# Reordering of the HGRN2 level steps on the scalar and vector engines, and new hand-off of the product PSUM pairs in the post-norms

A Trainium2 kernel in raw Bass, reviewed for correctness before it was run.

## The reference

~~~python
import math
import jax, jax.numpy as jnp
from jax import lax
import numpy as np
D_MODEL = 1024
BATCH = 1
SEQ = 256
DEPTH = 1
CHUNK = 64
RET_HEADS = 4
RET_HEAD_DIM = D_MODEL // 8
RET_WIDTH = RET_HEADS * RET_HEAD_DIM
POOL_WINDOWS = (2, 4, 8, 16)
POOL_GROUPS = len(POOL_WINDOWS)
POOL_GROUP_DIM = D_MODEL // 8
POOL_WIDTH = POOL_GROUPS * POOL_GROUP_DIM
MIX_WIDTH = RET_WIDTH + POOL_WIDTH
IN_WIDTH = 4 * RET_WIDTH + POOL_WIDTH
D_FF = ((8 * D_MODEL // 3 + 127) // 128) * 128
CONV_WIDTH = 3
ROPE_BASE = 10000.0
LN_EPS = 1e-5
RMS_EPS = 1e-6
DEEPNORM_ALPHA = (2.0 * DEPTH) ** 0.25
DEEPNORM_BETA = (8.0 * DEPTH) ** -0.25
def _layernorm(x, g, b):
    xf = x.astype(jnp.float32)
    mu = jnp.mean(xf, axis=-1, keepdims=True)
    var = jnp.mean(jnp.square(xf - mu), axis=-1, keepdims=True)
    y = (xf - mu) * lax.rsqrt(var + LN_EPS) * g.astype(jnp.float32) + b.astype(jnp.float32)
    return y.astype(x.dtype)
def _rope(t):
    s, dh = t.shape[1], t.shape[-1]
    inv_freq = ROPE_BASE ** (-jnp.arange(0, dh, 2, dtype=jnp.float32) / dh)
    ang = jnp.arange(s, dtype=jnp.float32)[:, None] * inv_freq[None, :]
    cos = jnp.cos(ang)[None, :, None, :]
    sin = jnp.sin(ang)[None, :, None, :]
    tf = t.astype(jnp.float32)
    t1, t2 = tf[..., : dh // 2], tf[..., dh // 2:]
    return jnp.concatenate([t1 * cos - t2 * sin, t1 * sin + t2 * cos], axis=-1)
def _retention(q, k, v):
    b, s, h, dh = q.shape
    nc = s // CHUNK
    log_gamma = jnp.log(1.0 - 2.0 ** (-5.0 - jnp.arange(h, dtype=jnp.float32)))
    idx = jnp.arange(CHUNK, dtype=jnp.float32)
    inner_decay = jnp.exp(log_gamma[:, None, None] * jnp.abs(idx[:, None] - idx[None, :]))
    q_decay = jnp.exp(log_gamma[None, :] * (idx[:, None] + 1.0))
    k_decay = jnp.exp(log_gamma[None, :] * (CHUNK - 1.0 - idx[:, None]))
    chunk_decay = jnp.exp(log_gamma * CHUNK)
    qc = q.reshape(b, nc, CHUNK, h, dh)
    kc = k.reshape(b, nc, CHUNK, h, dh)
    vc = v.reshape(b, nc, CHUNK, h, dh)
    scores = jnp.einsum('bnihd,bnjhd->bnhij', qc, kc) * inner_decay[None, None]
    inner = jnp.einsum('bnhij,bnjhe->bnihe', scores, vc)
    def step(state, inp):
        q_n, k_n, v_n = inp
        cross = jnp.einsum('bihd,bhde->bihe', q_n * q_decay[None, :, :, None], state)
        new_state = state * chunk_decay[None, :, None, None] + jnp.einsum(
            'bjhd,bjhe->bhde', k_n * k_decay[None, :, :, None], v_n)
        return new_state, cross
    state0 = jnp.zeros((b, h, dh, dh), jnp.float32)
    xs = (jnp.moveaxis(qc, 1, 0), jnp.moveaxis(kc, 1, 0), jnp.moveaxis(vc, 1, 0))
    _, cross = lax.scan(step, state0, xs)
    out = inner + jnp.moveaxis(cross, 0, 1)
    return out.reshape(b, s, h, dh)
def _pool_mixer(p, w_pool, pool_scale):
    b, s, _ = p.shape
    pf = p.astype(jnp.float32).reshape(b, s, POOL_GROUPS, POOL_GROUP_DIM)
    cs = jnp.cumsum(pf, axis=1)
    pos = jnp.arange(1, s + 1, dtype=jnp.float32)
    outs = []
    for gi, w in enumerate(POOL_WINDOWS):
        c = cs[:, :, gi]
        prev = jnp.pad(c, ((0, 0), (w, 0), (0, 0)))[:, :s]
        mean = (c - prev) / jnp.minimum(pos, float(w))[None, :, None]
        outs.append(mean - pf[:, :, gi])
    pooled = jnp.stack(outs, axis=2).astype(p.dtype)
    y = jnp.einsum('bsgc,gcd->bsgd', pooled, w_pool).reshape(b, s, POOL_WIDTH)
    return y * pool_scale
def _conv_ffn(x, w_up, conv_w, conv_b, w_down):
    s = x.shape[1]
    u = x @ w_up
    val, gate = u[..., :D_FF], u[..., D_FF:]
    gp = jnp.pad(gate, ((0, 0), (CONV_WIDTH - 1, 0), (0, 0)))
    h = conv_b + sum(gp[:, j:j + s] * conv_w[j] for j in range(CONV_WIDTH))
    return (jax.nn.silu(h) * val) @ w_down
def first_inputs(seed: int = 0) -> dict:
    key = jax.random.key(seed)
    ks = jax.random.split(key, 20)
    f32 = jnp.float32
    L = DEPTH
    x = jax.random.normal(ks[0], (BATCH, SEQ, D_MODEL), f32)
    sd = D_MODEL ** -0.5
    w_qk = jax.random.normal(ks[1], (L, D_MODEL, 2 * RET_WIDTH), f32) * sd
    w_v = jax.random.normal(ks[2], (L, D_MODEL, RET_WIDTH), f32) * sd * DEEPNORM_BETA
    w_g = jax.random.normal(ks[3], (L, D_MODEL, RET_WIDTH), f32) * sd
    w_p = jax.random.normal(ks[4], (L, D_MODEL, POOL_WIDTH), f32) * sd * DEEPNORM_BETA
    w_in = jnp.concatenate([w_qk, w_v, w_g, w_p], axis=-1)
    w_pool = jax.random.normal(ks[5], (L, POOL_GROUPS, POOL_GROUP_DIM, POOL_GROUP_DIM), f32) * POOL_GROUP_DIM ** -0.5
    pool_scale = 1.0 + 0.1 * jax.random.normal(ks[6], (L, POOL_WIDTH), f32)
    w_out = jax.random.normal(ks[7], (L, MIX_WIDTH, D_MODEL), f32) * MIX_WIDTH ** -0.5 * DEEPNORM_BETA
    ln1_g = 1.0 + 0.05 * jax.random.normal(ks[8], (L, D_MODEL), f32)
    ln1_b = 0.02 * jax.random.normal(ks[9], (L, D_MODEL), f32)
    w_up = jax.random.normal(ks[10], (L, D_MODEL, 2 * D_FF), f32) * sd * DEEPNORM_BETA
    conv_w = jax.random.normal(ks[11], (L, CONV_WIDTH, D_FF), f32) * CONV_WIDTH ** -0.5
    conv_b = 0.02 * jax.random.normal(ks[12], (L, D_FF), f32)
    w_down = jax.random.normal(ks[13], (L, D_FF, D_MODEL), f32) * D_FF ** -0.5 * DEEPNORM_BETA
    ln2_g = 1.0 + 0.05 * jax.random.normal(ks[14], (L, D_MODEL), f32)
    ln2_b = 0.02 * jax.random.normal(ks[15], (L, D_MODEL), f32)
    return {"x": x, "w_in": w_in, "w_pool": w_pool, "pool_scale": pool_scale, "w_out": w_out,
            "ln1_g": ln1_g, "ln1_b": ln1_b, "w_up": w_up, "conv_w": conv_w, "conv_b": conv_b,
            "w_down": w_down, "ln2_g": ln2_g, "ln2_b": ln2_b}
def first_block(x, w_in, w_pool, pool_scale, w_out, ln1_g, ln1_b, w_up, conv_w, conv_b,
              w_down, ln2_g, ln2_b):
    b, s, _ = x.shape
    for l in range(DEPTH):
        proj = x @ w_in[l]
        q, k, v, g, p = jnp.split(proj, [RET_WIDTH, 2 * RET_WIDTH, 3 * RET_WIDTH, 4 * RET_WIDTH], axis=-1)
        q = _rope(q.reshape(b, s, RET_HEADS, RET_HEAD_DIM))
        k = _rope(k.reshape(b, s, RET_HEADS, RET_HEAD_DIM)) * (RET_HEAD_DIM ** -0.5)
        v = v.reshape(b, s, RET_HEADS, RET_HEAD_DIM).astype(jnp.float32)
        ret = _retention(q, k, v)
        ret = ret * lax.rsqrt(jnp.mean(jnp.square(ret), axis=-1, keepdims=True) + RMS_EPS)
        ret = ret.reshape(b, s, RET_WIDTH).astype(x.dtype) * jax.nn.silu(g)
        pool = _pool_mixer(p, w_pool[l], pool_scale[l])
        mix = jnp.concatenate([ret, pool], axis=-1) @ w_out[l]
        x = _layernorm(DEEPNORM_ALPHA * x + mix, ln1_g[l], ln1_b[l])
        ffn = _conv_ffn(x, w_up[l], conv_w[l], conv_b[l], w_down[l])
        x = _layernorm(DEEPNORM_ALPHA * x + ffn, ln2_g[l], ln2_b[l])
    return x
Q_BLOCK = 128
HG_HEADS = 8
HG_DK = 128
HG_DV = D_MODEL // HG_HEADS
HG_KW = HG_HEADS * HG_DK
HG_VW = HG_HEADS * HG_DV
FOX_HEADS = 8
FOX_DH = 128
FOX_W = FOX_HEADS * FOX_DH
MEM_LEN = 256
MEM_HEADS = 4
MEM_DH = D_MODEL // MEM_HEADS
D_FF_2 = 2816
N_BRANCH = 2
EPS = 1e-6
IN_SPLITS = [HG_KW, HG_KW, HG_VW, HG_VW, FOX_W, FOX_W, FOX_W, FOX_HEADS, N_BRANCH * D_MODEL]
IN_COLS = sum(IN_SPLITS)
IN_OFFSETS = list(np.cumsum(IN_SPLITS)[:-1])
def rmsnorm(x, g):
    x32 = x.astype(jnp.float32)
    y = x32 * lax.rsqrt(jnp.mean(x32 * x32, axis=-1, keepdims=True) + EPS)
    return (y * g.astype(jnp.float32)).astype(x.dtype)
def swiglu(h, w_in, w_down):
    gate, up = jnp.split(h @ w_in, 2, axis=-1)
    return (jax.nn.silu(gate) * up) @ w_down
def hgrn2_chunkwise(q, f_logit, inp, lb):
    B, S = q.shape[0], q.shape[1]
    n = S // CHUNK
    f = lb + (1.0 - lb) * jax.nn.sigmoid(f_logit.astype(jnp.float32))
    logf = jnp.log(f)
    k = 1.0 - f
    q = jax.nn.silu(q.astype(jnp.float32))
    inp = inp.astype(jnp.float32)
    def to_chunks(t):
        return t.reshape(B, n, CHUNK, t.shape[2], t.shape[3]).transpose(1, 0, 3, 2, 4)
    qc, kc, ic = to_chunks(q), to_chunks(k), to_chunks(inp)
    bc = jnp.cumsum(to_chunks(logf), axis=3)
    mask = jnp.tril(jnp.ones((CHUNK, CHUNK), dtype=bool))[:, :, None]
    def step(state, xs):
        qt, kt, it, bt = xs
        diff = bt[:, :, :, None, :] - bt[:, :, None, :, :]
        decay = jnp.exp(jnp.where(mask, diff, -jnp.inf))
        a = jnp.einsum('bhtd,bhsd,bhtsd->bhts', qt, kt, decay)
        o_intra = jnp.einsum('bhts,bhsv->bhtv', a, it)
        o_inter = jnp.einsum('bhtd,bhdv->bhtv', qt * jnp.exp(bt), state)
        b_last = bt[:, :, -1:, :]
        new_state = jnp.exp(b_last[:, :, 0, :])[..., None] * state + jnp.einsum(
            'bhsd,bhsv->bhdv', kt * jnp.exp(b_last - bt), it)
        return new_state, o_intra + o_inter
    s0 = jnp.zeros((B, q.shape[2], HG_DK, HG_DV), jnp.float32)
    _, o = lax.scan(step, s0, (qc, kc, ic, bc))
    return o.transpose(1, 0, 3, 2, 4).reshape(B, S, HG_VW)
def fox_attention(q, k, v, f_logit):
    B, S, H, dh = q.shape
    n_blk = S // Q_BLOCK
    scale = 1.0 / math.sqrt(dh)
    c = jnp.cumsum(jax.nn.log_sigmoid(f_logit.astype(jnp.float32)), axis=1).transpose(0, 2, 1)
    k32 = k.astype(jnp.float32)
    v32 = v.astype(jnp.float32)
    qb = q.astype(jnp.float32).reshape(B, n_blk, Q_BLOCK, H, dh).transpose(1, 0, 3, 2, 4)
    cb = c.reshape(B, H, n_blk, Q_BLOCK).transpose(2, 0, 1, 3)
    kpos = jnp.arange(S)
    def block(args):
        qi, ci, blk = args
        s = jnp.einsum('bhqd,bkhd->bhqk', qi, k32) * scale
        s = s + ci[..., None] - c[:, :, None, :]
        qpos = blk * Q_BLOCK + jnp.arange(Q_BLOCK)
        s = jnp.where(kpos[None, :] <= qpos[:, None], s, -jnp.inf)
        p = jax.nn.softmax(s, axis=-1)
        return jnp.einsum('bhqk,bkhd->bqhd', p, v32)
    o = lax.map(block, (qb, cb, jnp.arange(n_blk)))
    return o.transpose(1, 0, 2, 3, 4).reshape(B, S, H * dh)
def mem_cross_attention(h, mem_n, w_mq, w_mkv, w_mo):
    B, S, _ = h.shape
    q = (h @ w_mq).reshape(B, S, MEM_HEADS, MEM_DH).astype(jnp.float32)
    k, v = jnp.split(mem_n @ w_mkv, 2, axis=-1)
    k = k.reshape(B, MEM_LEN, MEM_HEADS, MEM_DH).astype(jnp.float32)
    v = v.reshape(B, MEM_LEN, MEM_HEADS, MEM_DH).astype(jnp.float32)
    s = jnp.einsum('bqhd,bkhd->bhqk', q, k) * (1.0 / math.sqrt(MEM_DH))
    p = jax.nn.softmax(s, axis=-1)
    o = jnp.einsum('bhqk,bkhd->bqhd', p, v).reshape(B, S, D_MODEL).astype(h.dtype)
    return o @ w_mo
def second_inputs(seed: int = 0) -> dict:
    key = jax.random.key(seed)
    ks = iter(jax.random.split(key, 40))
    f32 = jnp.float32
    def w(shape, fan_in):
        return jax.random.normal(next(ks), shape, f32) * (fan_in ** -0.5)
    def gain(shape):
        return 1.0 + 0.05 * jax.random.normal(next(ks), shape, f32)
    L, D = DEPTH, D_MODEL
    return {
        "x": jax.random.normal(next(ks), (BATCH, SEQ, D), f32),
        "mem": jax.random.normal(next(ks), (BATCH, MEM_LEN, D), f32),
        "ffn1_pre_g": gain((L, D)),
        "ffn1_w_in": w((L, D, 2 * D_FF_2), D),
        "ffn1_w_down": w((L, D_FF_2, D), D_FF_2),
        "ffn1_post_g": gain((L, D)),
        "mix_pre_g": gain((L, D)),
        "w_in": w((L, D, IN_COLS), D),
        "hg_lb_logits": 0.5 * jax.random.normal(next(ks), (L + 1, HG_HEADS, HG_DK), f32),
        "hg_norm_g": gain((L, HG_VW)),
        "fox_f_bias": 1.0 + 0.5 * jax.random.normal(next(ks), (L, FOX_HEADS), f32),
        "w_branch_a": w((L, HG_VW, D), HG_VW),
        "w_branch_b": w((L, FOX_W, D), FOX_W),
        "b_gate": 0.02 * jax.random.normal(next(ks), (L, N_BRANCH * D), f32),
        "w_out": w((L, D, D), D),
        "mix_post_g": gain((L, D)),
        "mem_pre_g": gain((L, D)),
        "mem_kv_g": gain((L, D)),
        "w_mq": w((L, D, D), D),
        "w_mkv": w((L, D, 2 * D), D),
        "w_mo": w((L, D, D), D),
        "mem_post_g": gain((L, D)),
        "ffn2_pre_g": gain((L, D)),
        "ffn2_w_in": w((L, D, 2 * D_FF_2), D),
        "ffn2_w_down": w((L, D_FF_2, D), D_FF_2),
        "ffn2_post_g": gain((L, D)),
    }
def second_block(x, mem, ffn1_pre_g, ffn1_w_in, ffn1_w_down, ffn1_post_g,
              mix_pre_g, w_in, hg_lb_logits, hg_norm_g, fox_f_bias,
              w_branch_a, w_branch_b, b_gate, w_out, mix_post_g,
              mem_pre_g, mem_kv_g, w_mq, w_mkv, w_mo, mem_post_g,
              ffn2_pre_g, ffn2_w_in, ffn2_w_down, ffn2_post_g):
    B, S, D = x.shape
    lb_all = jnp.cumsum(jax.nn.softmax(hg_lb_logits.astype(jnp.float32), axis=0), axis=0)
    for l in range(DEPTH):
        h = rmsnorm(x, ffn1_pre_g[l])
        x = x + 0.5 * rmsnorm(swiglu(h, ffn1_w_in[l], ffn1_w_down[l]), ffn1_post_g[l])
        h = rmsnorm(x, mix_pre_g[l])
        q_a, f_a, i_a, g_a, q_b, k_b, v_b, f_b, gates = jnp.split(h @ w_in[l], IN_OFFSETS, axis=-1)
        o_a = hgrn2_chunkwise(q_a.reshape(B, S, HG_HEADS, HG_DK),
                              f_a.reshape(B, S, HG_HEADS, HG_DK),
                              i_a.reshape(B, S, HG_HEADS, HG_DV), lb_all[l])
        o_a = rmsnorm(o_a.astype(x.dtype), hg_norm_g[l]) * jax.nn.silu(g_a)
        y_a = o_a @ w_branch_a[l]
        o_b = fox_attention(q_b.reshape(B, S, FOX_HEADS, FOX_DH),
                            k_b.reshape(B, S, FOX_HEADS, FOX_DH),
                            v_b.reshape(B, S, FOX_HEADS, FOX_DH),
                            f_b + fox_f_bias[l])
        y_b = o_b.astype(x.dtype) @ w_branch_b[l]
        gate = jax.nn.sigmoid((gates + b_gate[l]).astype(jnp.float32)).reshape(B, S, N_BRANCH, D)
        y = (gate[:, :, 0] * y_a.astype(jnp.float32) + gate[:, :, 1] * y_b.astype(jnp.float32)).astype(x.dtype)
        x = x + rmsnorm(y @ w_out[l], mix_post_g[l])
        h = rmsnorm(x, mem_pre_g[l])
        mem_n = rmsnorm(mem, mem_kv_g[l])
        x = x + rmsnorm(mem_cross_attention(h, mem_n, w_mq[l], w_mkv[l], w_mo[l]), mem_post_g[l])
        h = rmsnorm(x, ffn2_pre_g[l])
        x = x + 0.5 * rmsnorm(swiglu(h, ffn2_w_in[l], ffn2_w_down[l]), ffn2_post_g[l])
    return x
def setup_inputs(seed=0):
    out = dict(first_inputs(seed))
    for name, value in second_inputs(seed + 1).items():
        if name != "x":
            out[name + "_2"] = value
    return out
def reference(
    x, w_in, w_pool, pool_scale, w_out, ln1_g, ln1_b, w_up, conv_w, conv_b, w_down, ln2_g,
    ln2_b, mem_2, ffn1_pre_g_2, ffn1_w_in_2, ffn1_w_down_2, ffn1_post_g_2, mix_pre_g_2, w_in_2,
    hg_lb_logits_2, hg_norm_g_2, fox_f_bias_2, w_branch_a_2, w_branch_b_2, b_gate_2, w_out_2,
    mix_post_g_2, mem_pre_g_2, mem_kv_g_2, w_mq_2, w_mkv_2, w_mo_2, mem_post_g_2, ffn2_pre_g_2,
    ffn2_w_in_2, ffn2_w_down_2, ffn2_post_g_2,
):
    x = first_block(
        x, w_in, w_pool, pool_scale, w_out, ln1_g, ln1_b, w_up, conv_w, conv_b, w_down, ln2_g,
        ln2_b,
    )
    return second_block(
        x, mem_2, ffn1_pre_g_2, ffn1_w_in_2, ffn1_w_down_2, ffn1_post_g_2, mix_pre_g_2, w_in_2,
        hg_lb_logits_2, hg_norm_g_2, fox_f_bias_2, w_branch_a_2, w_branch_b_2, b_gate_2,
        w_out_2, mix_post_g_2, mem_pre_g_2, mem_kv_g_2, w_mq_2, w_mkv_2, w_mo_2, mem_post_g_2,
        ffn2_pre_g_2, ffn2_w_in_2, ffn2_w_down_2, ffn2_post_g_2,
    )
_drawn_inputs = setup_inputs
def setup_inputs(seed=0):
    import zlib
    import numpy as np
    out = dict(_drawn_inputs(seed))
    spreads = {}
    factors = {'conv_b': 8.0, 'b_gate_2': 8.0, 'ffn2_pre_g_2': 3.106, 'ffn2_post_g_2': 4.236}
    for name, (base, spread) in spreads.items():
        noise = np.random.default_rng([zlib.crc32(name.encode()), seed]).standard_normal(out[name].shape)
        drawn = base * np.exp(spread * noise) if base else spread * noise
        out[name] = __import__('jax').numpy.asarray(drawn.astype(out[name].dtype))
    for name, factor in factors.items():
        out[name] = (out[name] * factor).astype(out[name].dtype)
    return out
~~~

## The kernel before

This version passed the check below.

Parts that the change does not touch are left out, as marked.

~~~python
from contextlib import ExitStack
import numpy as np
import concourse.bass as bass
from concourse import mybir
ALU = mybir.AluOpType
ACT = mybir.ActivationFunctionType
F32 = mybir.dt.float32
F32R = mybir.dt.float32r
BF16 = mybir.dt.bfloat16
U8 = mybir.dt.uint8
AX_X = mybir.AxisListType.X
P = 128
S = 256
TT = S // P
D = 1024
KC = D // P
NB = 512
RH = 4
FF = 2816
FC = FF // P
FB = FF // 256
CHUNK = 64
WIDTHS = (2, 4, 8, 16)
HH = 8
HALF = HH // 2
MH = 4
ALPHA = 2.0 ** 0.25
LN_EPS, RMS_EPS = 1e-5, 1e-6
SLOTS = 6
LEAD = 3
WARM = (6, 4)
GSLOTS = 3
LEVELS = (1, 2, 4, 8, 16, 32, 64)
NEG = -1e30
GAINS = ("ln1_g", "ln1_b", "ln2_g", "ln2_b", "ffn1_post", "mix_pre", "hg_norm", "gate0",
         "gate1", "mem_kv", "mix_post", "mem_pre", "mem_post", "ffn2_post")
NORMS = ("ret0", "ret1", "ret2", "ret3", "ln1", "ln2", "ffn1_pre", "ffn1_post", "mix_pre", "hg",
         "mem_kv", "mix_post", "mem_pre", "mem_post", "ffn2_pre", "ffn2_post")
BLOCKS = (("win1", 5), ("wout1", 2), ("up1", FB), ("down1", 0), ("upA", FB), ("downA", 0),
          ("win2", 18), ("brA", 2), ("brB", 2), ("mk", 2), ("wout2", 2), ("mva", 1), ("mq", 2), ("mvb", 1), ("mo", 2),
          ("upB", FB), ("downB", 0))
WIN1 = (("q", 0), ("k", 512), ("p", 2048), ("v", 1024), ("g", 1536))
WIN2 = (("f", 1024), ("f", 1536), ("q", 0), ("q", 512), ("i", 2048), ("i", 2560),
        ("fq", 4096), ("fq", 4608), ("fk", 5120), ("fk", 5632), ("fv", 6144), ("fv", 6656),
        ("g", 3072), ("g", 3584), ("gate", 7176), ("gate", 7688), ("gate", 8200), ("gate", 8712))
FLOGIT = 7168
FROWS = 32 + HH
HG_STEPS = tuple((hf, lv) for hf in range(2) for lv in (0, *LEVELS, 128))
HG_SLOT = {u: [] for u in range(36)}
for _n, _step in enumerate(HG_STEPS):
    _hf, _k = divmod(_n, len(HG_STEPS) // 2)
    HG_SLOT[8 + len(HG_STEPS) // 2 * _hf + _k].append(_n)
FOX_SLOT = {u: [] for u in range(36)}
for _n in range(HH + 2):
    FOX_SLOT[26 + _n].append(_n)
OA_SLOT = {30 + _g: _g for _g in range(4)}
def unit_starts():
    out, n = {}, 0
    for name, k in BLOCKS:
        out[name] = n
        n += 2 * k if k else FB
    out["end"] = n
    return out
TOKEN_UP1 = 2
UP1_BANKS = {2: 4, 3: 2, 4: 0, 5: 4, 6: 6, 7: 2, 8: 0, 9: 4, 10: 6}
PAIR_START = {"mq": 1, "mvb": 1}
def pair_plan():
    out, used = {}, [0, 0]
    for name, k in BLOCKS:
        for j in range(TOKEN_UP1 if name == "up1" else k or 2):
            pair = (j + PAIR_START.get(name, 0)) % 2
            out[name, j] = (pair, used[pair])
            used[pair] += 1
    return out
MEM_ORDER = (("mqT", 0), ("mqT", 1), ("ms", 0), ("ms", 1), ("mp", 0), ("mp", 1), ("mqT", 2), ("mqT", 3),
             ("mo", 0), ("mo", 1), ("ms", 2), ("ms", 3), ("mp", 2), ("mp", 3), ("mo", 2), ("mo", 3))
def aux_plan():
    order, out, used = [], {}, [0] * 8
    def use(key, bank=None):
        n = len(order)
        bank = 4 + n % 4 if bank is None else bank
        order.append(key)
# ... lines 83 to 109 left out
    for u in range(36):
# ... lines 111 to 113 left out
        if u == 7:
            use(("flog", 1))
        if u >= 2 and last and WIN2[j - 1][0] in ("f", "q", "fq", "fk"):
            for g in range(2):
                use((WIN2[j - 1][0] + "T", 2 * ((j - 1) % 2) + g))
        for n in HG_SLOT[u]:
            hf, lv = HG_STEPS[n]
            for g in range(1 if lv else 2):
                use(("lv", hf, lv, g))
# ... lines 123 to 145 left out
HALVES = {"wout1": (1, 0), "mo": (0, 1)}
HALF_ORDER = {"wout1": ((1, 1), (0, 1), (0, 0), (1, 0)), "mo": ((0, 0), (1, 0), (0, 1), (1, 1))}
UNIT = unit_starts()
PAIR = pair_plan()
AUX = aux_plan()
NS = {name: TT * n for n, name in enumerate(NORMS)}
NS["mix_half"] = NS["ret0"]
def build(nc, dram, out_dram):
    ctx = ExitStack()
    with ctx:
        nc_sem = {}
        def sem(name):
            if name not in nc_sem:
                nc_sem[name] = ctx.enter_context(nc.semaphore(name))
# ... lines 160 to 163 left out
        def place(name, shape, dt, at):
            size = int(np.prod(shape[1:])) * {F32: 4, F32R: 4, BF16: 2, U8: 1}[dt]
            marks[name] = (at, at + size)
            assert base <= at and at + size <= top, (name, at, size, top)
            return nc.alloc_sbuf_tensor_at(name, shape, dt, offset=at)
        KB = 1024
# ... lines 170 to 179 left out
        for name, shape, dt in (
            ("ident", [P, P], F32), ("identb", [P, P], BF16), ("causal", [P, P], BF16),
            ("levelmask", [P, 8, P], U8), ("starts", [P, S], BF16),
            ("sums", [P, TT * len(NORMS)], F32), ("roots", [P, TT * len(NORMS)], F32),
            ("recips", [P, TT * len(NORMS)], F32), ("moments", [P, TT, 12], F32),
            ("meanvar", [P, TT, 2], F32), ("identr", [P, HH], F32R), ("eps", [P, 2 + 2 * TT], F32), ("negmax", [P, HH, 2], F32),
            ("expsum", [P, HH, 2], F32), ("crossref", [P, HALF], F32)):
# ... lines 187 to 274 left out
        ps = ctx.enter_context(nc.psum_tensor("ps", [P, 8, NB], F32))
# ... lines 276 to 294 left out
        ROOT_ORDER = (("ret", 0),) + tuple((name, tt) for names in (
# ... lines 296 to 334 left out
        PRODUCT_OF = {"ffn1_post": "downA", "mem_post": "mo", "ffn2_post": "downB"}
        TILE_SIGNALS = (("wout1", 2), ("down1", 3), ("downA", 3), ("wout2", 1), ("mo", 2), ("downB", 3))
        def product_at(name, tt, n):
            before = sum(k for other, k in TILE_SIGNALS[:[o for o, _ in TILE_SIGNALS].index(name)])
            if name == "wout2":
# ... lines 340 to 347 left out
        def _(sync):
# ... lines 349 to 408 left out
            for tt in range(TT):
                for q in range(2):
                    c = slice(q * NB, (q + 1) * NB)
                    sync.wait_ge(x_ready, x_at("ffn2_post", tt, q))
                    sync.dma_start(out_dram[tt * P:(tt + 1) * P, c], x[:, tt, c]).then_inc(out_stored, 16)
            sync.wait_ge(out_stored, 16 * 2 * TT)
        @block.gpsimd
        def _(pool):
# ... lines 417 to 425 left out
            def rotate(j, dst):
                pool.wait_ge(pair_taken[j], taken("win1", j)[1])
                if j:
                    pool.wait_ge(sem("rope_done"), j)
# ... lines 430 to 461 left out
        def _(pe):
# ... lines 463 to 482 left out
            def wait_pair(name, j):
                n, used = PAIR[name, j]
                if used:
                    pe.wait_ge(pair_taken[n], used)
            def half_block(name, j, half, th=xt_high, tr=xt_rest, between=None):
                if half == 0:
# ... lines 489 to 642 left out
            rotated_transposes(1, "k", rk)
            pe.wait_ge(pair_taken[0], taken("win1", 2)[1])
            pe.wait_ge(consts1_landed, 16 * CONSTS1)
            for g in range(2):
# ... lines 647 to 669 left out
            wait_taken(*(("rscore", h) for h in range(RH)))
            pe.wait_ge(pair_taken[1], taken("win1", 3)[1])
            for tt in range(TT):
                out = aux(("rout", tt))
# ... lines 674 to 704 left out
            def conv_transposes(j):
                pe.wait_ge(pair_taken[j % 2], taken("up1", j)[1])
                for key, off in ((("convg", j), 256), (("convv", j), 0)):
                    transposes(key, [gv[:, j % 2, tt, off + c * P:off + (c + 1) * P]
# ... lines 709 to 711 left out
            def feature_half(j, half):
# ... lines 713 to 715 left out
                if half == 0:
                    if before is not None:
                        wait_conv_done(before)
                    elif bank < 4:
                        pe.wait_ge(pair_taken[bank // 2], taken("up1", bank // 2)[1])
                    elif bank == 6:
                        wait_taken(*((key, i) for i in range(TOKEN_UP1) for key in ("convg", "convv")))
# ... lines 723 to 757 left out
            def hidden_transposes(u_name, h_name, j):
                n, count = taken(u_name, j)
                pe.wait_ge(pair_taken[n], count)
                transposes((h_name, j), [hid[:, j % 2, tt, c * P:(c + 1) * P]
                                         for c in range(2) for tt in range(TT)])
# ... lines 763 to 777 left out
            def levels(n):
                hf, lv = HG_STEPS[n]
                pe.wait_ge(sem("level_ready"), n + 1)
                if lv == 0:
                    wait_taken(("qT", 2 * hf), ("qT", 2 * hf + 1))
# ... lines 783 to 840 left out
            for u in range(36):
# ... lines 842 to 857 left out
                if u >= 2 and half == 1 and WIN2[j - 1][0] in ("f", "q", "fq", "fk"):
                    n, count = taken("win2", j - 1)
                    pe.wait_ge(pair_taken[n], count)
                    for g in range(2):
                        transposes((WIN2[j - 1][0] + "T", 2 * ((j - 1) % 2) + g),
# ... lines 863 to 893 left out
            full_block("wout2", 0)
            pe.wait_ge(pair_taken[0], taken("mk", 0)[1])
            pe.wait_ge(pair_taken[1], taken("mk", 1)[1])
            for g in range(4):
                transposes(("mkT", g), [kstage[:, tt, c * P:(c + 1) * P] for c in (2 * g, 2 * g + 1) for tt in range(TT)])
# ... lines 899 to 904 left out
            def mem_query_transposes(j):
                n, count = taken("mq", j)
                pe.wait_ge(pair_taken[n], count)
                for g in (2 * j, 2 * j + 1):
                    transposes(("mqT", g), [qstage[:, tt, c * P:(c + 1) * P] for c in (2 * g, 2 * g + 1) for tt in range(TT)])
# ... lines 910 to 928 left out
            def first_heads():
                mem_query_transposes(1)
                pe.wait_ge(pair_taken[PAIR["mva", 0][0]], taken("mva", 0)[1])
                mem_outputs(0)
                mem_outputs(1)
            def last_heads():
                pe.wait_ge(pair_taken[PAIR["mvb", 0][0]], taken("mvb", 0)[1])
                mem_outputs(2)
                mem_outputs(3)
# ... lines 938 to 963 left out
        def _(act):
# ... lines 965 to 1014 left out
            def take_block(name, j, dst, func=ACT.Copy, **how):
                n, _ = taken(name, j)
                act.activation(dst, block_values(name, j), func, **how).then_inc(pair_taken[n], 1)
            def roots_of(src, name, tt, width, offset):
                assert ROOT_ORDER[root[0]] == (name, tt), (name, tt, ROOT_ORDER[root[0]])
# ... lines 1020 to 1044 left out
            def square_half(tt, n, total):
                act.wait_ge(*product_at(PRODUCT_OF[total], tt, n))
                out = partsum[:, 0, tt:tt + 1] if n == 0 else sums[:, NS[total] + tt:NS[total] + tt + 1]
                act.activation(junk_s[:, n, :], pair_of[n][:, tt, :], ACT.Square, scale=D ** -0.5, accum_out=out)\
                    .then_inc(sem("squared"), 1)
                squared[0] += 1
            def post_norm(name, tt):
                act.wait_ge(sem("squared"), squared[0])
                part_offset(tt)
                square_half(tt, 1, name)
                settle()
                act.wait_ge(sem("squared"), squared[0])
                c = NS[name] + tt
                roots_of(sums[:, c:c + 1], name, tt, 1, partsum[:, 1, tt:tt + 1])
            def mix_post_norm(tt):
                act.wait_ge(*product_at("wout2", tt, 1))
                c = NS["mix_post"] + tt
                step(act.activation(y[:, tt, NB:D], pair_of[1][:, tt, :], ACT.Square, scale=D ** -0.5,
# ... lines 1063 to 1105 left out
            for g in range(2):
                out = aux(("pooly", g))
                for c in range(2):
                    ins = act.activation(pooly[:, 2 * g + c, :], out[:, c * S:(c + 1) * S], ACT.Copy,
                                         scale=small["pscale"][:, 2 * g + c:2 * g + c + 1])
                    if c == 0:
                        step(ins)
# ... lines 1113 to 1117 left out
            for tt in range(TT):
                act.activation(rsq[:, tt, :], aux(("rout", tt)), ACT.Square, scale=P ** -0.5).then_inc(sem("ret_squares"), 1)
            act.wait_ge(sem("ret_sums"), TT)
            roots_of(sums[:, 0:TT * RH], "ret", 0, TT * RH, eps[:, 1:2])
# ... lines 1122 to 1131 left out
            def conv_values(j):
# ... lines 1133 to 1138 left out
                for c in range(2):
                    f = 2 * j + c
                    act.activation(conv[:, j % 2, c, :], out[:, c * S:(c + 1) * S], ACT.Identity,
                                   scale=small["convw"][:, 3 * f + 2:3 * f + 3],
                                   bias=small["convb"][:, f:f + 1]).then_inc(sem("conv_last"), 1)
                act.wait_ge(*((aux_taken[6], AUX["convg", j][2] + 1) if j < TOKEN_UP1 else (sem("conv_taps"), j - TOKEN_UP1 + 1)))
# ... lines 1145 to 1169 left out
            def ffn(u_name, d_name, h_name, pre, after, following):
# ... lines 1171 to 1175 left out
                def up_block(j):
# ... lines 1177 to 1180 left out
                    for tt in range(TT):
                        c = NS[pre] + tt
                        act.activation(act_[:, j % 2, tt, :], gate_values[:, tt, :], ACT.Silu, scale=recips[:, c:c + 1])\
                            .then_inc(sem("silu_done"), 1)
                    if j:
# ... lines 1186 to 1207 left out
            def scaled(name, j, dst, func=ACT.Copy, factor="mix_pre", signal=None):
                values = block_values(name, j)
                for tt in range(TT):
                    c = NS[factor] + tt
                    ins = act.activation(dst[:, tt, :], values[:, tt, :], func, scale=recips[:, c:c + 1])
                    if tt == 0:
                        step(ins)
                ins.then_inc(signal or pair_taken[taken(name, j)[0]], 1)
            def fox_log_sigmoids():
                act.wait_ge(aux_taken[AUX["flog", 0][1]], AUX["flog", 0][2] + 1)
                step(act.activation(flabs[:, :, :], flog[:, :, :], ACT.Abs))
                settle()
                act.activation(flabs[:, :, :], flabs[:, :, :], ACT.Exp, scale=-1.0).then_inc(sem("flog_exp"), 1)
                act.wait_ge(sem("flog_exp"), 1)
                act.activation(flabs[:, :, :], flabs[:, :, :], ACT.Ln, bias=1.0).then_inc(sem("flog_ln"), 1)
            def level_exp(n):
                hf, lv = HG_STEPS[n]
                hs = slice(HALF * hf, HALF * hf + HALF)
                if lv == 0:
                    return
                act.wait_ge(sem("level_diff"), n - hf)
                if lv == 128:
                    act.activation(he[:, :, 0:P], he[:, :, 0:P], ACT.Exp, scale=-1.0)
                    act.activation(he[:, :, P:P + CHUNK], hb[:, hs, P:P + CHUNK], ACT.Exp)
                    ins = act.activation(he[:, :, P + CHUNK:S], he[:, :, P + CHUNK:S], ACT.Exp)
                else:
                    e = he[:, :, :].rearrange("p h (n t) -> p (h n) t", t=2 * lv)
                    b = hb[:, hs, :].rearrange("p h (n t) -> p (h n) t", t=2 * lv) if lv == 64 else e
                    act.activation(e[:, :, 0:lv], e[:, :, 0:lv], ACT.Exp, scale=-1.0)
                    ins = act.activation(e[:, :, lv:2 * lv], b[:, :, lv:2 * lv], ACT.Exp)
                ins.then_inc(sem("level_exp"), 1)
            for u in range(36):
                split_to(UNIT["win2"] + u + 5)
                j, half = divmod(u, 2)
                what = WIN2[j][0]
                c = slice((j % 2) * NB, (j % 2 + 1) * NB)
                if u == 0:
                    scales[0] += 1
                    act.wait_ge(sem("scales_ready"), scales[0])
                if u == 4:
                    fox_log_sigmoids()
                if u == 8:
                    act.wait_ge(sem("fcum_ready"), 1)
                    for c0, w in ((0, P), (P, S)):
                        act.activation(fbias[0:FROWS, c0:c0 + w], fcum[:, 0:w], ACT.Copy).then_inc(sem("fcum_high"), 1)
                if u == 5:
                    scaled("win2", j, stage[:, j % 2, :, :], ACT.Tanh, "mix_half", sem("q_tanh"))
                if half and j and WIN2[j - 1][0] in ("f", "q", "fq", "fk"):
                    w, k = WIN2[j - 1][0], (j - 1) % 2
                    if w == "f":
                        act.wait_ge(sem("f_ready"), k + 1)
                        act.activation(hb[:, HALF * k:HALF * k + HALF, :], he[:, :, :], ACT.Ln).then_inc(sem("f_log"), 1)
                    else:
                        for g in range(2):
                            dst = {"q": hq, "fq": fqT, "fk": fkT}[w][:, HALF * k + 2 * g:HALF * k + 2 * g + 2, :]
                            take((w + "T", 2 * k + g), dst, scale={"q": 0.5, "fq": P ** -0.5, "fk": 1.0}[w])
                if half:
                    if what == "f":
                        scaled("win2", j, stage[:, j % 2, :, :], ACT.Sigmoid)
                    elif what == "q":
                        if u != 5:
                            scaled("win2", j, stage[:, j % 2, :, :], ACT.Tanh, "mix_half", sem("q_tanh"))
                    elif what == "g":
                        act.wait_ge(sem("level_exp"), len(HG_STEPS) - 2)
                        scaled("win2", j, hg[:, :, c], ACT.Tanh, "mix_half", sem("g_tanh"))
                    elif what in ("fq", "fk"):
                        scaled("win2", j, stage[:, j % 2, :, :])
                    elif what == "i":
                        scaled("win2", j, hi_[:, :, c])
                    elif what == "fv":
                        scaled("win2", j, fv[:, :, c])
                    else:
                        g = j - 14
                        act.wait_ge(pair_taken[j % 2], taken("win2", j)[1])
                        d = gate[g // 2][:, :, c]
                        act.activation(d, d, ACT.Tanh, scale=0.5).then_inc(sem("gate_tanh"), 1)
                for n in HG_SLOT[u]:
                    if n == 0:
                        level_exp(1)
                    elif n + 1 < len(HG_STEPS):
                        level_exp(n + 1)
                    if n == len(HG_STEPS) - 1:
                        def src(tt):
                            for key in (("hgo", a, b) for a in range(2) for b in range(TT)):
                                act.wait_ge(aux_taken[AUX[key][1]], AUX[key][2] + 1)
                            return ho[:, :, tt, :]
                        for tt in range(TT):
                            square_tile("hg", tt, src(tt), junk_h[:, tt, :].rearrange("p (n c) -> p n c", n=2))
                if u in OA_SLOT:
                    tt, q = divmod(OA_SLOT[u], 2)
                    group_to_high(("oa", OA_SLOT[u]), at_high[:, 4 * q:4 * q + 4, tt * P:(tt + 1) * P])
                for n in FOX_SLOT[u]:
                    if 1 <= n < HH + 1:
                        take(("fp", n - 1), fpT[:, (n - 1) % 2, :])
                    if n < HH:
                        act.wait_ge(sem("fox_max"), TT * (n + 1))
                        _, bank, _ = AUX["fs", n]
                        out = aux(("fs", n))
                        for tt in range(TT):
                            c0, c1 = (0, P) if tt == 0 else (P, P + S)
                            ins = act.activation(fp[:, n % 2, c0:c1], out[:, c0:c1], ACT.Exp,
# ... lines 1309 to 1330 left out
            for g in range(4):
                take(("mkT", g), mkT[:, 2 * g:2 * g + 2, :])
            act.wait_ge(pair_taken[0], taken("wout2", 0)[1])
            root_table()
            for tt in range(TT):
# ... lines 1336 to 1397 left out
            tile_groups("f2", 1)
            ffn("upB", "downB", "hB", "ffn2_pre", "mem_post", "end")
            for tt in range(TT):
                if tt == 0:
                    root_table()
                square_half(tt, 0, "ffn2_post")
                post_norm("ffn2_post", tt)
            assert split[0] == UNIT["end"]
        @block.vector
        def _(vec):
# ... lines 1408 to 1453 left out
            def block_values(name, j):
                vec.wait_ge(unit_used, filled(name, j))
                return pair_of[taken(name, j)[0]]
            def took_block(name, j, ins):
                ins.then_inc(pair_taken[taken(name, j)[0]], 1)
            def gain(name):
                n = GAINS.index(name)
                vec.wait_ge(gain_landed[n % GSLOTS], 16 * (n // GSLOTS + 1))
                return gains[:, n % GSLOTS, :]
            def recip_roots(name, tt=0, cols=1):
                vec.wait_ge(roots_ready, root_count[name, tt])
                c = NS.get(name, 0) + tt
                step(vec.reciprocal(recips[:, c:c + cols], roots[:, c:c + cols]))
                settle()
                return recips[:, c:c + 1]
            def halves(ap):
                return ap.rearrange("p (n c) -> p n c", n=2)
            halves_of = [slice(0, NB), slice(NB, D)]
            def gained(name, after, tt, q):
                c, g = halves_of[q], gain(name)
                vec.wait_ge(x_ready, x_at(after, tt, q))
                vec.tensor_tensor(y[:, tt, c], x[:, tt, c], g[:, c], ALU.mult).then_inc(normed, 1)
            squared = [0]
            def half_scaled(name, scale, tt, n):
                c, g = halves_of[n], gain(name)
                squared[0] += 1
                vec.wait_ge(sem("squared"), squared[0])
                step(vec.scalar_tensor_tensor(y[:, tt, c], pair_of[n][:, tt, :], scale, g[:, c], ALU.mult, ALU.mult))
            def post_norm(name, scale, tt, following=None):
                half_scaled(name, scale, tt, 1)
                r = recip_roots(name, tt)
                if tt == 1:
                    for n in range(2):
                        vec.sem_inc(pair_taken[n], 1)
                for n, c in enumerate(halves_of):
                    vec.scalar_tensor_tensor(x[:, tt, c], y[:, tt, c], r, x[:, tt, c], ALU.mult, ALU.add)\
                        .then_inc(x_ready, 1)
                    if following:
                        gained(following, name, tt, n)
            def mix_post_norm(tt):
                r, g = recip_roots("mix_post", tt), gain("mix_post")
                for n, c in enumerate(halves_of):
                    if n == 0:
                        step(vec.scalar_tensor_tensor(y[:, tt, c], y[:, tt, c], r, g[:, c], ALU.mult, ALU.mult))
                        settle()
                    else:
                        ins = vec.scalar_tensor_tensor(y[:, tt, c], pair_of[n][:, tt, :], r, g[:, c], ALU.mult, ALU.mult)
                        if tt == 0:
                            step(ins)
                            settle()
                        else:
                            ins.then_inc(pair_taken[n], 1)
                            vec.wait_ge(pair_taken[n], PAIR["wout2", n][1] + 1)
                    vec.scalar_tensor_tensor(x[:, tt, c], y[:, tt, c], 1.0, x[:, tt, c], ALU.mult, ALU.add)\
                        .then_inc(x_ready, 1)
                    gained("mem_pre", "mix_post", tt, n)
            def fox_scale(h):
# ... lines 1511 to 1518 left out
            def half_stats(product, tt, n):
                c = slice(n * NB, (n + 1) * NB)
                vec.wait_ge(*product_at(product, tt, n))
                ins = vec.scalar_tensor_tensor(y[:, tt, c], x[:, tt, c], ALPHA, pair_of[n][:, tt, :], ALU.mult, ALU.add)
                if tt == 0:
                    step(ins)
                    settle()
                else:
                    ins.then_inc(pair_taken[n], 1)
                    vec.wait_ge(pair_taken[n], PAIR[product, n][1] + 1)
                step(vec.bn_stats(moments[:, tt, 6 * n:6 * n + 6], y[:, tt, c]))
                if n == 1:
# ... lines 1531 to 1576 left out
            for tt in range(TT):
# ... lines 1578 to 1581 left out
                vec.wait_ge(aux_taken[AUX["rout", tt][1]], AUX["rout", tt][2] + 1)
                vec.wait_ge(pair_taken[0], taken("win1", 4)[1])
                vec.tensor_tensor(o, o, rg[:, tt, :], ALU.mult).then_inc(sem("ret_ready"), 1)
            split_to(UNIT["wout1"] + 4)
# ... lines 1586 to 1719 left out
            def diff(n):
                hf, lv = HG_STEPS[n]
                b = hb[:, HALF * hf:HALF * hf + HALF, :]
                vec.wait_ge(sem("level_ready"), n)
                if lv == 128:
                    cr = small["crossref"]
# ... lines 1726 to 1738 left out
            def apply_decays(n):
                hf, lv = HG_STEPS[n]
                hs = slice(HALF * hf, HALF * hf + HALF)
                vec.wait_ge(sem("level_exp"), n - hf)
                t = P if lv == 128 else lv
                view = lambda ap: ap.rearrange("p h (n t) -> p (h n) t", t=2 * t)
# ... lines 1745 to 1747 left out
                vec.tensor_tensor(o[:, :, t:2 * t], e[:, :, t:2 * t], q[:, :, t:2 * t], ALU.mult)\
                    .then_inc(sem("level_ready"), 1)
            def place_scores(n):
                hf, lv = HG_STEPS[n]
                if lv == 128:
                    src = aux(("lv", hf, lv, 0)).rearrange("p (h t) -> p h t", h=HALF)
                    took(("lv", hf, lv, 0), vec.tensor_copy(ha[:, :, S:S + P], src))
                    return
                m = levelmask[:, (0, *LEVELS).index(lv), :]
                if lv:
                    keys = P - lv
# ... lines 1759 to 1780 left out
                    step(vec.scalar_tensor_tensor(flog[:, tt, :], z[:, tt, 0, :], factor[tt], small["flb"][:, :], ALU.mult, ALU.add))
                settle()
                for tt in range(TT):
                    ins = vec.scalar_tensor_tensor(flog[:, tt, :], z[:, tt, 1, :], factor[tt], flog[:, tt, :], ALU.mult, ALU.add)
                    if tt == 0:
                        step(ins)
                took(("flog", 0), ins)
                vec.wait_ge(aux_taken[AUX["flog", 0][1]], AUX["flog", 0][2] + 1)
                step(vec.tensor_scalar(flmin[:, :, :], flog[:, :, :], 0.0, None, ALU.min))
                settle()
            for u in range(36):
                for n in HG_SLOT[u]:
                    hf, lv = HG_STEPS[n]
                    if lv == 0:
                        for g in range(2):
                            key = ("qT", 2 * hf + g)
                            vec.wait_ge(aux_taken[AUX[key][1]], AUX[key][2] + 1)
                    elif n != 1:
                        apply_decays(n)
                    if n == 0:
                        apply_decays(1)
                    elif n + 1 < len(HG_STEPS) and HG_STEPS[n + 1][1]:
                        diff(n + 1)
                if u == 5:
                    vec.wait_ge(sem("flog_ln"), 1)
                    for c0 in (0, FROWS - HH):
                        vec.tensor_tensor(flogs[:, :, c0:c0 + HH], flabs[:, :, :], flmin[:, :, :], ALU.subtract)\
                            .then_inc(sem("flog_ready"), 1)
                if u == 7:
                    src = ps[0:FROWS, AUX["flog", 1][1], 0:S]
                    aux(("flog", 1))
                    took(("flog", 1), vec.tensor_tensor_scan(fcum[:, :], fones[:, :], src, 0.0, ALU.mult, ALU.add))
                    vec.wait_ge(aux_taken[AUX["flog", 1][1]], AUX["flog", 1][2] + 1)
                    step(vec.memset(fbias[:, :].bitcast(F32), 0.0))
                    settle()
                    vec.sem_inc(sem("fcum_ready"), 1)
                for n in FOX_SLOT[u]:
                    if 1 <= n < HH + 1:
                        fox_scale(n - 1)
                split_to(UNIT["win2"] + u + 5)
                for n in FOX_SLOT[u]:
                    if n < HH:
                        src = aux(("fs", n))
# ... lines 1824 to 1833 left out
                if u == 7:
                    diff(1)
                if half and j and WIN2[j - 1][0] == "f":
                    k = (j - 1) % 2
                    if k:
                        vec.wait_ge(sem("f_log"), k)
                    for g in range(2):
                        src = aux(("fT", 2 * k + g))
                        for c in range(2):
                            h = HALF * k + 2 * g + c
                            ins = vec.tensor_scalar(he[:, 2 * g + c, :], src[:, c * S:(c + 1) * S], lb[:, 1, h:h + 1],
                                                    lb[:, 0, h:h + 1], ALU.mult, ALU.add)
                            if c == 0:
                                step(ins)
                        took(("fT", 2 * k + g), ins)
                    settle()
                    for g in range(2):
                        vec.wait_ge(aux_taken[AUX["fT", 2 * k + g][1]], AUX["fT", 2 * k + g][2] + 1)
                    vec.tensor_scalar(hk[:, HALF * k:HALF * k + HALF, :], he[:, :, :], -1.0, 1.0, ALU.mult, ALU.add)\
                        .then_inc(sem("f_ready"), 1)
                    vec.wait_ge(sem("f_log"), k + 1)
                    for h in range(HALF * k, HALF * k + HALF):
                        step(vec.tensor_tensor_scan(hb[:, h, :], scanstart[:, :], hb[:, h, :], 0.0, ALU.mult, ALU.add))
                    settle()
                for n in HG_SLOT[u]:
                    hf, lv = HG_STEPS[n]
                    if lv == 0:
                        vec.wait_ge(sem("level_ready"), n + 1)
                    place_scores(n)
                    if lv == 128:
                        for tt in range(TT):
                            took(("hgo", hf, tt), vec.tensor_copy(ho[:, hf, tt, :], aux(("hgo", hf, tt))))
                        if hf == 0:
                            vec.memset(ha[:, :, :], 0.0).then_inc(sem("level_ready"), 1)
                if half:
                    if what == "q" and u != 5:
                        vec.wait_ge(sem("q_tanh"), j % 2 + 1)
                        take_silu(j, stage[:, j % 2, :, :])
                    elif what == "g":
                        vec.wait_ge(sem("g_tanh"), j % 2 + 1)
                        take_silu(j, hg[:, :, c])
                    elif what == "gate":
                        g = (j - 14) // 2
                        bias, values = gain(f"gate{g}")[:, c], block_values("win2", j)
                        for tt in range(TT):
                            ins = vec.scalar_tensor_tensor(gate[g][:, tt, c], values[:, tt, :], factor[tt], bias, ALU.mult, ALU.add)
                            if tt == 0:
                                step(ins)
# ... lines 1882 to 1884 left out
                if u == 5:
                    vec.memset(ha[:, :, :], 0.0).then_inc(sem("level_ready"), 1)
                if u == 8:
                    vec.wait_ge(sem("fcum_high"), 2)
# ... lines 1889 to 1901 left out
                if u in (27, 29):
                    for pair in range(2):
                        vec.wait_ge(pair_taken[pair], taken("win2", 12 + pair)[1])
                    settle()
                    tt = (u - 27) // 2
# ... lines 1907 to 1935 left out
            for j in range(2):
                c = slice(j * NB, (j + 1) * NB)
                d = gate[1][:, :, c]
                took_block("brB", j, vec.tensor_tensor(d, d, block_values("brB", j), ALU.mult))
                vec.wait_ge(pair_taken[j], taken("brB", j)[1])
                vec.tensor_tensor(y[:, :, c], gate[0][:, :, c], d, ALU.add).then_inc(sem("y2_ready"), 1)
                if j == 0:
# ... lines 1943 to 1999 left out
            tile_groups("f2", 1)
            ffn("upB", "downB", "hB", "ffn2_pre", "end")
            for tt in range(TT):
                half_scaled("ffn2_post", 0.5, tt, 0)
                post_norm("ffn2_post", 0.5, tt)
            assert split[0] == UNIT["end"]
def constants():
# ... lines 2007 to 2015 left out
    for n in LEVELS:
        pairs = (s // (2 * n) == t // (2 * n)) & (s % (2 * n) < n)
        levels.append(np.tile(pairs[:, t[0] % (2 * n) >= n], (1, TT)))
# ... lines 2019 to 2038 left out
_VECTORS = {"ln1_g": "ln1_g", "ln1_b": "ln1_b", "ln2_g": "ln2_g", "ln2_b": "ln2_b",
            "ffn1_post": "ffn1_post_g_2", "mix_pre": "mix_pre_g_2",
            "hg_norm": "hg_norm_g_2", "mem_kv": "mem_kv_g_2", "mix_post": "mix_post_g_2",
            "mem_pre": "mem_pre_g_2", "mem_post": "mem_post_g_2",
            "ffn2_post": "ffn2_post_g_2"}
_WEIGHTS = ["w_in", "w_out", "w_up", "w_down", "ffn1_w_in_2", "ffn1_w_down_2", "w_in_2", "w_branch_a_2",
            "w_branch_b_2", "w_out_2", "w_mq_2", "w_mkv_2", "w_mo_2", "ffn2_w_in_2", "ffn2_w_down_2", "w_pool"]
def kernel(**inputs):
# ... lines 2047 to 2064 left out
    for name, a in laid.items():
        a = np.ascontiguousarray(a)
        arrays[f"in_{name}_dram"] = a
        dram[name] = nc.dram_tensor(f"in_{name}_dram", a.shape, mybir.dt.from_np(a.dtype), kind="ExternalInput").ap()
    out = nc.dram_tensor("out_0_dram", (S, D), F32, kind="ExternalOutput").ap()
# ... lines 2070 to 2073 left out
~~~

## The change

The change shortens three waits. The exponentials of the cross-chunk step of the first head half are issued at the start of their slot, and the diagonal scores are placed right after the first decays instead of after the weight splits. In the post-norms the vector engine's last scaled read of each product pair releases that pair directly, so the tensor engine can go on sooner. In the final norm the gain multiply starts as soon as the `downB` product is ready, instead of following the scalar engine's square.

~~~diff
--- before.py
+++ after.py
@@ -45,8 +45,9 @@
         ("g", 3072), ("g", 3584), ("gate", 7176), ("gate", 7688), ("gate", 8200), ("gate", 8712))
 FLOGIT = 7168
 FROWS = 32 + HH
 HG_STEPS = tuple((hf, lv) for hf in range(2) for lv in (0, *LEVELS, 128))
+EARLY_LEVEL = (0, 128)
 HG_SLOT = {u: [] for u in range(36)}
 for _n, _step in enumerate(HG_STEPS):
     _hf, _k = divmod(_n, len(HG_STEPS) // 2)
     HG_SLOT[8 + len(HG_STEPS) // 2 * _hf + _k].append(_n)
@@ -1243,8 +1244,10 @@
                 c = slice((j % 2) * NB, (j % 2 + 1) * NB)
                 if u == 0:
                     scales[0] += 1
                     act.wait_ge(sem("scales_ready"), scales[0])
+                if EARLY_LEVEL in [HG_STEPS[n + 1] for n in HG_SLOT[u] if n + 1 < len(HG_STEPS)]:
+                    level_exp(HG_STEPS.index(EARLY_LEVEL))
                 if u == 4:
                     fox_log_sigmoids()
                 if u == 8:
                     act.wait_ge(sem("fcum_ready"), 1)
@@ -1283,9 +1286,9 @@
                         act.activation(d, d, ACT.Tanh, scale=0.5).then_inc(sem("gate_tanh"), 1)
                 for n in HG_SLOT[u]:
                     if n == 0:
                         level_exp(1)
-                    elif n + 1 < len(HG_STEPS):
+                    elif n + 1 < len(HG_STEPS) and HG_STEPS[n + 1] != EARLY_LEVEL:
                         level_exp(n + 1)
                     if n == len(HG_STEPS) - 1:
                         def src(tt):
                             for key in (("hgo", a, b) for a in range(2) for b in range(TT)):
@@ -1476,17 +1479,23 @@
             squared = [0]
             def half_scaled(name, scale, tt, n):
                 c, g = halves_of[n], gain(name)
                 squared[0] += 1
-                vec.wait_ge(sem("squared"), squared[0])
-                step(vec.scalar_tensor_tensor(y[:, tt, c], pair_of[n][:, tt, :], scale, g[:, c], ALU.mult, ALU.mult))
+                if name == "ffn2_post":
+                    vec.wait_ge(*product_at("downB", tt, n))
+                else:
+                    vec.wait_ge(sem("squared"), squared[0])
+                ins = vec.scalar_tensor_tensor(y[:, tt, c], pair_of[n][:, tt, :], scale, g[:, c], ALU.mult, ALU.mult)
+                if tt == 0 or name == "ffn2_post":
+                    step(ins)
+                else:
+                    ins.then_inc(pair_taken[n], 1)
             def post_norm(name, scale, tt, following=None):
                 half_scaled(name, scale, tt, 1)
                 r = recip_roots(name, tt)
-                if tt == 1:
-                    for n in range(2):
-                        vec.sem_inc(pair_taken[n], 1)
                 for n, c in enumerate(halves_of):
+                    if tt == 1 and name != "ffn2_post":
+                        vec.wait_ge(pair_taken[n], PAIR[PRODUCT_OF[name], n][1] + 1)
                     vec.scalar_tensor_tensor(x[:, tt, c], y[:, tt, c], r, x[:, tt, c], ALU.mult, ALU.add)\
                         .then_inc(x_ready, 1)
                     if following:
                         gained(following, name, tt, n)
@@ -1798,8 +1807,10 @@
                     elif n != 1:
                         apply_decays(n)
                     if n == 0:
                         apply_decays(1)
+                        vec.wait_ge(sem("level_ready"), n + 1)
+                        place_scores(0)
                     elif n + 1 < len(HG_STEPS) and HG_STEPS[n + 1][1]:
                         diff(n + 1)
                 if u == 5:
                     vec.wait_ge(sem("flog_ln"), 1)
@@ -1856,8 +1867,10 @@
                         step(vec.tensor_tensor_scan(hb[:, h, :], scanstart[:, :], hb[:, h, :], 0.0, ALU.mult, ALU.add))
                     settle()
                 for n in HG_SLOT[u]:
                     hf, lv = HG_STEPS[n]
+                    if n == 0:
+                        continue
                     if lv == 0:
                         vec.wait_ge(sem("level_ready"), n + 1)
                     place_scores(n)
                     if lv == 128:
~~~

## The check

The check is the build for the chip, then a run in the instruction-level simulator with its race detector on. The run must end, and the outputs must be finite and agree with the reference within bounds. The ways it can end:

A. it passes
B. a data race: two accesses to the same memory (SBUF, PSUM or DRAM) that nothing orders, a PSUM bank conflict among them
C. a semaphore race: a wait that different increments can meet, or an increment or clear that is not ordered with a wait and can change what the wait sees
D. deadlock or hang: instructions wait on each other for ever, whether the build finds the cycle, the simulator stops, or the run times out
E. NaN or inf turns up in an output or on the way
F. wrong values: finite, but they differ from the reference by more than the check allows
G. a read of memory that was never written or still holds another tile's data, or an access out of bounds
H. the build refuses the kernel: no space, an operand or instruction that the hardware rules do not allow, or a check of the builder such as low-precision accumulation
I. the chip stops the program with an error

## The review, before the run

**Final norm, PSUM reads (least trust).** `half_scaled` used to wait on `sem("squared")`. That covered the product and also the end of the scalar engine's read of the same tile. For `ffn2_post` the wait is now `vec.wait_ge(*product_at("downB", tt, n))`.

`square_half` on the scalar engine waits on the same thing: `act.wait_ge(*product_at(PRODUCT_OF[total], tt, n))`. It then reads `pair_of[n][:, tt, :]` for the Square. The vector engine reads the same `pair_of[n][:, tt, :]` in its `scalar_tensor_tensor`.

Each such slice is 512 fp32, one whole bank, over 128 partitions. One semaphore value frees both engines, and nothing orders the two reads. This holds for all four (tt, n). The `squared` increment still exists, but the vector engine no longer waits on it here.

Both accesses are reads, so no bytes are corrupted in the ordinary sense. The Trainium skill's PSUM page says, however, that ScalarE and VectorE on one bank and quadrant collide, reads against reads included.

The visible code otherwise serialises such pairs. The scalar engine waits for `TT * (n + 1)` of `fox_max` before it reads either tile of the shared `fs` bank. `q_tanh` comes before `take_silu`. The old `squared` wait had no data reason beyond the product itself. The open question is whether the detector counts read against read.

**Pair release, `ffn1_post` and `mem_post`.** At tt = 1 the multiply carries `ins.then_inc(pair_taken[n], 1)`, replacing one `sem_inc` per pair, so the count stays one per block. Here the vector engine still waits on `squared`, so the scalar read of that tile precedes the release. The tt = 0 read is earlier in the same in-order queue, the pattern the `gate` blocks already use.

`downA` and `mo` have no `PAIR_START`, so pair equals n and the self-wait `PAIR[PRODUCT_OF[name], n][1] + 1` is the value just produced. It orders the write of `y` before its read. At tt = 0, and for `ffn2_post`, `step` plus the `settle` in `recip_roots` does that. Dropping the release after `downB` is harmless, because no later block uses a pair.

**Early `level_exp(8)`.** `(0, 128)` is n = 8, so the trigger is n = 7, u = 15. It waits for `level_diff` ≥ 8, which `diff(8)` supplies at the head of vector u = 15, after `apply_decays(7)`. That needs `level_exp` ≥ 7, which the scalar engine issued at u = 14. The fqT takes it now precedes are not needed by vector u = 14 or by `levels(6)`, so there is no cycle.

The old call is skipped by `!= EARLY_LEVEL`. Counts stay 8 after n = 8 and 9 after n = 10. `he` is still guarded by `level_ready` 8 and `level_diff` 8.

**Early `place_scores(0)`.** At u = 8 it waits for the tensor engine's `levels(0)`. That needs `level_ready` ≥ 1 (the u = 5 memset of `ha`) and qT 0 and 1, which the scalar engine takes at u = 7. The weights of unit 8 were split several trips earlier: by u = 7 `split_to` has reached `win2 + 12`. Delaying the vector split of u = 8 therefore does not starve the tensor engine.

`apply_decays(1)` before it depends on scalar u = 8, as it already did. The `continue` prevents a second take of the two `lv` banks. The memset of `ha` is complete before the placement.

**`y`, shapes and numerics.** The product wait puts the tensor engine's earlier use of `y` before the new write. Operands, dtypes and arithmetic are unchanged, and no new uninitialised read appears.

The only place not closed by a line is the shared bank in the final norm.

A 0.32, B 0.58, C 0.02, D 0.04, E 0.005, F 0.015, G 0.01, H 0.005, I 0.005

Forecast: B.

## The result

The version failed with a data race.

~~~text
PsumBankConflict: PSUM bank conflict (core 0): Activation READ(ps) and the earlier DVE READ(ps) both use PSUM bank 0, partitions 0-31, and nothing orders them: the earlier instruction is DVE instruction #821 and engine Activation is only synchronized with DVE instructions through #820. Two engines may not access one 2048-byte PSUM bank within the same 32-partition quadrant at the same time, reads included and whether or not their bytes overlap (here partitions 0-127 on DVE and 0-127 on Activation): the bank is one single-ported RAM per partition and the hardware does not arbitrate. On trn2 the NEFF runs to completion and NRT reports TRAINIUM_NC_ERROR_TYPE_PSUM_COLLISION (NRT_EXEC_COMPLETED_WITH_ERR, code 1004), a colliding read can return corrupted data and a colliding Activation or DVE write is mostly dropped; measured for every pairing of a PE write, an Activation read or write and a DVE read or write in one block, clean across quadrants and across banks. Order the two with a semaphore wait, or put them on different banks. (neuron-cc's scheduler fences such pairs, in a pass concourse does not run; Tile serializes the accesses to each PSUM bank.)
Prior Instruction I-9811 : DVE TensorScalarPtr wait:S[tile_done]>=12 out=[dt.float32@y_53_set:[[2048, 128], [1, 512]]] in=[dt.float32@ps_set:[[4096, 128], [1, 512]], 0.5, dt.float32@gains_56_set+1024:[[3072, 128], [1, 512]]] op0=AluOpType.mult reverse0=False op1=AluOpType.mult reverse1=False apply_transpose=False is_tensor_scalar_addr=False is_scalar_tensor_tensor=True is_tensor_tensor_scan=False negate_second_output=False  update:S[vector_steps]++1
Current Instruction I-8250 : ACT Activation wait:S[tile_done]>=12 out=[dt.float32@junk_s_79_set:[[1024, 128], [1, 512]], dt.float32@eps_68_set+2:[[6, 128], [1, 1]]] in=[dt.float32@ps_set:[[4096, 128], [1, 512]], 0, 0.03125, 0] func=ActivationFunctionType.Square  update:S[squared]++1
~~~

## The repair

A later version passed the same check. Against the failing version:

~~~diff
--- before.py
+++ after.py
@@ -1474,32 +1474,29 @@
             halves_of = [slice(0, NB), slice(NB, D)]
             def gained(name, after, tt, q):
                 c, g = halves_of[q], gain(name)
                 vec.wait_ge(x_ready, x_at(after, tt, q))
                 vec.tensor_tensor(y[:, tt, c], x[:, tt, c], g[:, c], ALU.mult).then_inc(normed, 1)
             squared = [0]
             def half_scaled(name, scale, tt, n):
                 c, g = halves_of[n], gain(name)
                 squared[0] += 1
-                if name == "ffn2_post":
-                    vec.wait_ge(*product_at("downB", tt, n))
-                else:
-                    vec.wait_ge(sem("squared"), squared[0])
+                vec.wait_ge(sem("squared"), squared[0])
                 ins = vec.scalar_tensor_tensor(y[:, tt, c], pair_of[n][:, tt, :], scale, g[:, c], ALU.mult, ALU.mult)
-                if tt == 0 or name == "ffn2_post":
+                if tt == 0:
                     step(ins)
                 else:
                     ins.then_inc(pair_taken[n], 1)
             def post_norm(name, scale, tt, following=None):
                 half_scaled(name, scale, tt, 1)
                 r = recip_roots(name, tt)
                 for n, c in enumerate(halves_of):
-                    if tt == 1 and name != "ffn2_post":
+                    if tt == 1:
                         vec.wait_ge(pair_taken[n], PAIR[PRODUCT_OF[name], n][1] + 1)
                     vec.scalar_tensor_tensor(x[:, tt, c], y[:, tt, c], r, x[:, tt, c], ALU.mult, ALU.add)\
                         .then_inc(x_ready, 1)
                     if following:
                         gained(following, name, tt, n)
             def mix_post_norm(tt):
                 r, g = recip_roots("mix_post", tt), gain("mix_post")
                 for n, c in enumerate(halves_of):
                     if n == 0:
~~~

## Which parts matter

Each of these was run through the same check:

- only the part of the repair at lines 1483 to 1488 (from `if name == "ffn2_post":`) of the failing version: passed the check
- only the part of the repair at lines 1496 to 1496 (from `if tt == 1 and name != "ffn2_post":`) of the failing version: failed with a data race, as before

## Why

**The lines.** In `half_scaled` the change gives `ffn2_post` its own wait: `vec.wait_ge(*product_at("downB", tt, n))`. The vector engine then reads `pair_of[n][:, tt, :]` in its `scalar_tensor_tensor`. On the scalar engine, `square_half` waits with `act.wait_ge(*product_at(PRODUCT_OF[total], tt, n))`, which is the same product, and reads the same `pair_of[n][:, tt, :]` for `ACT.Square`. One semaphore value therefore frees both engines onto one bank.

**The arithmetic.** `TILE_SIGNALS` puts 2 + 3 + 3 + 1 + 2 = 11 signals before `downB`. Its first signal is therefore number 12, and both printed instructions carry `wait:S[tile_done]>=12`.

The vector instruction writes `y` at offset 0, which is tt = 0 and n = 0. It reads `gains` at +1024, and `ffn2_post` is entry 13 of `GAINS` with 13 % `GSLOTS` = 1, so that matches. The first input of each printed instruction is `ps` at offset 0 with 512 fp32 over 128 partitions, which is the whole of bank 0. This is the first half of the first token tile in the final norm.

**Order of events.** When `tile_done` reaches 12 either engine may start. In this run the vector read, DVE instruction #821, came first. The Activation engine was synchronized with DVE only through #820, so its read was not ordered after the vector read. Nor was the vector read ordered after the Square: the Square still does `.then_inc(sem("squared"), 1)`, but the vector engine no longer waited on it for this norm. The checker counts reads against reads, so it reported the pair. The other three (tt, n) have the same construction; the message names only the first.

**The repair.** Restoring `vec.wait_ge(sem("squared"), squared[0])` for every norm removes the fault. `squared` rises when the Square completes, both engines count (tt, n) in the same order, and so the vector read begins after the scalar read of that bank has ended. This is a real order between the two reads, not a change that only quiets the check. The price is the early start that the change wanted.

**What the parts show.** Lines 1483 to 1488 alone pass, and line 1496 alone fails as before. Line 1496, which adds the self-wait on `pair_taken` for `ffn2_post` at tt = 1, has nothing to do with the race.

The first part also holds line 1488, `if tt == 0 or name == "ffn2_post":`. Lines 1483 to 1486 were not run apart from it. Line 1488 gives `step(ins)` either way at tt = 0, where the reported pair lies; at tt = 1 it chooses which semaphore the multiply increments after its read, and no line shown has the scalar Square wait for that increment, so the wait is almost certainly the cure. The smallest repair would be the wait alone, keeping `step(ins)` for `ffn2_post` (not run).

**What stays in.** The repair leaves the early `level_exp`, the early `place_scores(0)`, and the release of `ffn1_post` and `mem_post` pairs from the multiply. The repaired version passed with all of them.

**Not settled.** With the first part alone, the tt = 1 multiply of `ffn2_post` does not go through `step`, and line 1496 still skips the self-wait, yet the run passed. The lines shown do not fully say what ordered that write of `y` before its read. The reciprocal's `step` and the `settle` in `recip_roots` are a candidate.

## On a chip

Harm is to be expected on a chip: the Trainium skill's PSUM page states that a ScalarE read and a VectorE read overlapping on one bank and quadrant raise `PSUM_COLLISION`, end the run with status 1004 and mostly return wrong data. The tool message agrees, saying that a colliding read can return corrupted data. Whether the two reads would overlap at this place on silicon was not run, but both are released by the same semaphore value.

## The review in hindsight

The review forecast B and named the right place. What decided it was comparing the two waits and finding that `half_scaled` and `square_half` hang on the same `product_at` value, then observing that "the vector engine no longer waits on it here". It also read the old `squared` wait as having no data reason beyond the product, which suggests that its purpose was keeping the engines apart.

One sentence, true as it stands, stopped short: "Both accesses are reads, so no bytes are corrupted in the ordinary sense." Neither access writes the bank, but colliding reads can return wrong data, so `y` and the sum of squares may both be wrong. The doubt over whether the detector counts read against read kept 0.32 on A; the message settles it, reads included.

Three places it called safe, namely the early `level_exp`, the early placement and the release of the `ffn1_post` and `mem_post` pairs, remain in the version that passed. The dropped release after `downB`, which it called harmless, was put back by the repair, and no passing run shown leaves it out.

## What to carry to other kernels

When a wait between the scalar and vector engines looks redundant because both only read, check whether they read the same PSUM bank and quadrant. There the wait may be what keeps the reads apart: two readers on different engines, released by one producer semaphore and with nothing else ordering them, are a bank conflict. When a change swaps a wait on another reader for a wait on the producer, list every engine that the producer's signal releases and the bank each one touches. If the early start is wanted, the two reads need different banks or quadrants, or some other order between them.
